# A change to a kernel

A Trainium2 kernel in raw Bass. Each change is traced through the code before it is run; then its result is given, and at the end why.

## The inputs

From the reference program:

~~~python
D_MODEL = 1024
BATCH = 1
SEQ = 256
DEPTH = 2
HEAD_DIM = 64
NA_HEADS = 8
DIFF_HEADS = 4
GQA_Q_HEADS = 8
GQA_KV_HEADS = 2
BRANCH_WIDTH = 512
N_BRANCHES = 3
D_FF = 2816
GRID_W = 64
NA_WIN_ROWS = 8
NA_WIN_COLS = 16
WINDOW = 128
BLOCK = 128
T5_BUCKETS = 32
T5_MAX_DIST = 128
T5_HEADS = DIFF_HEADS + GQA_Q_HEADS
NEG_INF = -1e30
EPS = 1e-6
PROJ_SPLITS = (
    NA_HEADS * HEAD_DIM, NA_HEADS * HEAD_DIM, NA_HEADS * HEAD_DIM,
    DIFF_HEADS * 2 * HEAD_DIM, DIFF_HEADS * 2 * HEAD_DIM, DIFF_HEADS * 2 * HEAD_DIM,
    GQA_Q_HEADS * HEAD_DIM, GQA_KV_HEADS * HEAD_DIM, GQA_KV_HEADS * HEAD_DIM,
)
W_IN_COLS = sum(PROJ_SPLITS)
PROJ_OFFSETS = tuple(sum(PROJ_SPLITS[:i + 1]) for i in range(len(PROJ_SPLITS) - 1))
DEPTH_2 = 1
CTX_LEN = 256
ATTN_HEADS = 8
ATTN_KV_HEADS = 2
GQA_GROUP = ATTN_HEADS // ATTN_KV_HEADS
RET_HEADS = 4
RET_QK_DIM = 64
RET_V_DIM = 128
ATTN_WIDTH = ATTN_HEADS * HEAD_DIM
RET_WIDTH = RET_HEADS * RET_V_DIM
PROJ_DIM = sum(PROJ_SIZES)
def setup_inputs(seed=0):
    out = dict(first_inputs(seed))
    for name, value in second_inputs(seed + 1).items():
        if name != "x":
            out[name + "_2"] = value
    return out
def setup_inputs(seed=0):
    import zlib
    import numpy as np
    out = dict(_drawn_inputs(seed))
    spreads = {}
    factors = {'b_gate': 8.0,
     'na_rpb': 3.671,
     'diff_subln_g': 3.543,
     'gqa_sink': 8.0,
     'b_ada_2': 5.007,
     'norm1_g_2': 3.627,
     'attn_q_norm_2': 8.0,
     'attn_k_norm_2': 8.0,
     'ret_gn_g_2': 5.542,
     'ret_gn_b_2': 8.0,
     'norm2_g_2': 3.077,
     'moe_b_grp_2': 8.0,
     'moe_b_exp_2': 7.673}
    for name, (base, spread) in spreads.items():
        noise = np.random.default_rng([zlib.crc32(name.encode()), seed]).standard_normal(out[name].shape)
        drawn = base * np.exp(spread * noise) if base else spread * noise
        out[name] = jnp.asarray(drawn.astype(out[name].dtype))
    for name, factor in factors.items():
        out[name] = (out[name] * factor).astype(out[name].dtype)
    return out
~~~

## The kernel

This version passes the check below. Parts that the changes do not touch are left out, as marked.

~~~python
import math
from contextlib import ExitStack
import numpy as np
import concourse.bass as bass
from concourse import mybir
ALU = mybir.AluOpType
ACT = mybir.ActivationFunctionType
F32 = mybir.dt.float32
FR = mybir.dt.float32r
U32 = mybir.dt.uint32
I32 = mybir.dt.int32
AX = mybir.AxisListType
P = 128
T = 256
TT = T // P
D = 1024
KD = D // P
DEPTH = 2
FF_BLOCKS = 2816 // 256
BR = 3
HD = 64
NA_H, DIFF_H, GQA_H = 8, 4, 8
NEG = -1e30
EPS = 1e-6
NA_ROWS = 7
NA_RUN = 5 * P + 64
# ... lines 27 to 40 left out
PIECE = 1024
WORK = 4
CONST = {}
# ... lines 44 to 54 stand in the diff
                       ("q_gain", 106, 1), ("k_gain", 107, 1),
                       ("c", 128, 8), ("c_ctx", 136, 8), ("b_ada", 144, 48), ("norm1", 192, 8),
                       ("norm2", 200, 8), ("final2", 208, 8), ("gn_g", 216, 4), ("gn_b", 220, 4)):
    VEC[_name] = (_at, _n)
VEC_A, VEC_B = 108, 96
def constants():
    c = np.zeros((P, CONST_N + 2 * P), np.float32)
    def put(name, a):
        at, n = CONST[name]
        c[:a.shape[0], at:at + n] = a
# ... lines 65 to 81 left out
    put("rope_turn", turn)
    blk = np.zeros((P, P), np.float32)
    blk[:64, :64] = 1.0
    blk[64:, 64:] = 1.0
    put("head_ones", blk)
# ... lines 87 to 92 stand in the diff
    first = np.array([8, 12, 16, 23, 32, 46, 64, 91])
    large = 7 + np.sum(n[:, None] >= first[None], axis=1)
    bucket = np.where(rel > 0, 16, 0) + np.where(n < 8, n, large)
    put("bucket", (np.arange(32)[:, None] == bucket[None]).astype(np.float32))
    window = np.zeros((12, 512), np.float32)
    window[4:, n > 128] = NEG
    put("window", window)
# ... lines 100 to 105 stand in the diff
        plan.extend([(kind, key, c, 0), (kind, key, c, 1)])
    def ffn(key):
        for b in range(FF_BLOCKS + 1):
            if b < FF_BLOCKS:
                add("ffn_gate", key, b)
                add("ffn_up", key, b)
            if b:
                add("ffn_down", key, b - 1)
    for l in range(DEPTH):
        ffn((l, 0))
        for c in range(15):
            add("w_in", l, c)
        for s in range(36):
            if s < 24:
                plan.append(("w_gate", l, s // 2, s % 2))
            j = s - 12
            if 0 <= j < 24 and j % 2 == 0:
                plan.append(("w_branch", l, j // 2, 0))
# ... lines 124 to 131 stand in the diff
    for b in range(BLOCKS):
        for t in range(2):
            add("moe_gate", b, t)
            add("moe_up", b, t)
    return plan
SPLIT = ("ffn_gate", "ffn_up", "ffn_down", "w_in", "w_gate", "moe_gate", "moe_up")
# ... lines 138 to 148 left out
    def step(self, k=1):
        self.n += k
        return self.n - 1
def build(nc, I, out):
    ctx = ExitStack()
    with ctx:
        def sb(name, shape, dt=F32):
            return ctx.enter_context(nc.sbuf_tensor(name, shape, dt))
        def ev(name):
            return ctx.enter_context(nc.semaphore(name))
        ps = ctx.enter_context(nc.psum_tensor("ps", [P, 8, 512], F32))
# ... lines 160 to 162 left out
        xT = sb("xT", [P, KD, T])
# ... lines 164 to 166 left out
        rs = sb("rs", [P, T])
# ... lines 168 to 182 left out
        table = sb("table", [32, 12])
        dec = sb("dec", [P, 8])
        dect = sb("dect", [P, 8])
# ... lines 186 to 192 stand in the diff
        rb = sb("rb", [P, 36])
        LG = sb("LG", [P, 2, 8])
# ... lines 195 to 197 left out
        Wd = sb("Wd", [P, TT, EXPERTS])
# ... lines 199 to 204 left out
        hl = sb("hl", [P, KD, T], FR)
        def zone(*wanted):
            with ExitStack() as place_of:
                return [place_of.enter_context(nc.sbuf_tensor(*w)) for w in wanted]
        V, QK, yT, gT, Z, T5, S, PT, hh = zone(
# ... lines 210 to 216 stand in the diff
            place, slot, blocks, scan, first, W_extra = zone(
            ("h2h", [P, TT, D], FR), ("h2l", [P, TT, D], FR), ("XT", [P, 2, 2, KD * P], FR),
            ("Sel", [P, 2, TT, P], FR), ("Sel_a", [P, TT, P], F32), ("SelW", [P, 2, TT, P], F32),
            ("SelW_a", [P, TT, P], F32), ("SelT", [P, 2, T], F32),
# ... lines 221 to 228 left out
        R = flat(QK[:, :, :]).rearrange("p (h n) -> p h n", h=NA_H)
        xtok = flat(hT[:, :, :]).rearrange("p (a n) -> p a n", a=TT)
        ctok = flat(yT[:, 0:8, :]).rearrange("p (a n) -> p a n", a=TT)
        otok = flat(mT[:, :, :]).rearrange("p (a n) -> p a n", a=TT)
        vrow = PT[:, 0, 0:256].rearrange("p (a n) -> p a n", a=2)
        padt = PT[:, 0, 256:384]
# ... lines 235 to 240 stand in the diff
        VA = flat(V[:, :, :])[:, 0:512].rearrange("p (a n) -> p a n", a=4)
        raw = flat(Z[:, :, :]).rearrange("p (a n) -> p a n", a=6)
        tmpD = flat(mT[:, :, :])[:, 0:512]
        earlier, slot_no = moe_const[:, 0:P], moe_const[:, P:2 * P]
        def const(name, rows=P):
            at, n = CONST[name]
            return C[0:rows, at:at + n]
        def col(name, k=0):
            return vec[:, VEC[name][0] + k:VEC[name][0] + k + 1]
        def cols(name):
            at, n = VEC[name]
            return vec[:, at:at + n]
# ... lines 253 to 259 stand in the diff
        raw_loaded = [ev(f"raw_loaded{i}") for i in range(RAW)]
        high_ready = ev("high_ready")
# ... lines 262 to 267 left out
        work_ready = ev("work_ready")
        work_free = ev("work_free")
        acc_ready = ev("acc_ready")
# ... lines 271 to 280 left out
        m_ready = ev("merged_ready")
# ... lines 282 to 285 left out
        act_setup = ev("act_setup")
# ... lines 287 to 302 left out
        route = ev("route_ready")
        last_ready = ev("last_results_ready")
# ... lines 305 to 310 stand in the diff
        plain_no = {i: n for n, i in enumerate(i for i in range(len(plan)) if i not in split_no)}
        moe_first = next(n for n, i in enumerate(split_at) if plan[i][0] == "moe_gate")
# ... lines 313 to 331 left out
        def piece_source(kind, key, c, half):
# ... lines 333 to 336 left out
            if kind == "w_branch":
                return I["w_branch"][key, c // 4].rearrange("(k p) n -> p k n", p=P)[:, :, (c % 4) * 256:(c % 4 + 1) * 256]
            if kind in ("ffn_gate", "ffn_up"):
                w = I["ffn_w_gate" if kind == "ffn_gate" else "ffn_w_up"][key[0], key[1]]
            elif kind in ("moe_gate", "moe_up"):
# ... lines 342 to 355 stand in the diff
            rows(0, 0, 48, I["norm_g"].rearrange("l i (k p) -> (l i k) p", p=P))
            rows(0, 48, 8, I["final_g"].rearrange("(k p) -> k p", p=P))
            rows(0, 56, 48, I["b_gate"].rearrange("l (k p) -> (l k) p", p=P))
            rows(0, 104, 2, I["diff_subln_g"])
            for half in range(2):
                sp.dma_start(vrow[106:107, 0, half * 64:half * 64 + 64], I["attn_q_norm_2"]).then_inc(loads, 16)
                sp.dma_start(vrow[107:108, 0, half * 64:half * 64 + 64], I["attn_k_norm_2"]).then_inc(loads, 16)
# ... lines 363 to 370 left out
            sp.dma_start(table[:, :], I["rel_bias_table"]).then_inc(loads, 16)
            def spread(dst, src, n):
                row = bass.AP(tensor=src.tensor, offset=0, ap=[[0, P], [1, n]])
                sp.dma_start(dst, row).then_inc(loads, 16)
            spread(sink[:, :], I["gqa_sink"], 16)
            spread(lamrow, I["diff_lambda"], 512)
            spread(dec[:, 0:4], I["ret_decay_fwd_2"], 4)
            spread(dec[:, 4:8], I["ret_decay_bwd_2"], 4)
            spread(rb[:, 0:4], I["moe_b_grp_2"], 4)
# ... lines 380 to 388 stand in the diff
                        else:
                            sp.wait_ge(plain_used, plain_no[i - RAW] + 1)
                    if kind == "moe_gate" and c == 0 and half == 0:
                        expert = sp.value_load(expert_of[0:1, key:key + 1], min_val=0, max_val=EXPERTS - 1)
                    src = piece_source(kind, expert if kind in ("moe_gate", "moe_up") else key, c, half)
                    dst = W[:, i % RAW, :].rearrange("p (k n) -> p k n", k=src.shape[1])
                    sp.dma_start(dst, src).then_inc(raw_loaded[i % RAW], 16)
                    if kind == "moe_up" and c == 1 and half == 1:
                        w = I["moe_w_down_2"][0, bass.ds(expert, 1)].rearrange("o (k p) n -> p (o k) n", p=P)
                        for k in range(HIDDEN):
                            d = key * HIDDEN + k
                            if d >= DOWN:
                                sp.wait_ge(down_used, d - DOWN + 1)
                            sp.dma_start(WD[:, d % DOWN:d % DOWN + 1, :], w[:, k:k + 1, :])\
# ... lines 403 to 409 stand in the diff
            stream(0, RAW)
            sp.wait_ge(pad_ready, due(pad_ready))
            for l in range(DEPTH):
                for h in range(NA_H):
                    at = (l * NA_H + h) * NA_ROWS
                    sp.dma_start(padt[at:at + NA_ROWS, 48:79], I["na_rpb"][l, h, 4:11, :]).then_inc(pad_load, 16)
            stream(RAW, moe_at)
            sp.wait_ge(table_ready, 1)
# ... lines 418 to 420 left out
            for j in range(4):
                sp.wait_ge(otile, due(otile))
                tt, q = j // 2, j % 2
                sp.dma_start(out[0, tt * P:(tt + 1) * P, q * 512:(q + 1) * 512],
                                        otok[:, tt, q * 512:(q + 1) * 512]).then_inc(stored, 16)
            sp.wait_ge(stored, due(stored, 64))
        @block.tensor
# ... lines 428 to 434 stand in the diff
                    ins.then_inc(then, 1)
# ... lines 436 to 441 stand in the diff
                elif st["down"]:
                    ins.then_inc(down_used, st["down"])
                    st["down"] = 0
                return ins
            def mm3(o, stat, mov, start, stop, then=None):
                mm(o, stat[0], mov[0], start, False)
                mm(o, stat[0], mov[1], False, False)
                mm(o, stat[1], mov[0], False, stop, then=then)
            def begin():
                if turns.n >= WORK:
                    pe.wait_ge(work_free, turns.n - WORK + 1)
                return ps[:, turns.bank(), :]
            def dve_did(n):
                pe.wait_ge(work_free, n + 1)
            def take(kind):
                i = st["taken"]
                assert plan[i][0] == kind, (plan[i], kind)
                st["taken"] += 1
                if i in split_no:
                    n = split_no[i]
                    pe.wait_ge(low_ready, n + 1)
                    return split_place(n)[0:2]
                pe.wait_ge(raw_loaded[i % RAW], 16 * (i // RAW + 1))
                return W[:, i % RAW, :]
            def done_pair(n=1):
                st["pairs"] += n
            def done_plain(n=1):
                st["plain"] += n
            def at(w, a, n=P):
# ... lines 471 to 476 stand in the diff
                    if k % 2 == 0:
                        pe.wait_ge(sq_ready, due(sq_ready))
                    mm(bank[:, 0:T], ones[:, :], mT[:, k, :], k == 0, k == KD - 1,
                       then=work_ready if k == KD - 1 else None)
                turns.step()
            def two_tiles(kind, bank, h_wait=False, then=None):
                for half in range(2):
                    w = take(kind)
                    for f in range(2):
                        for j in range(4):
                            k = 4 * half + j
                            if h_wait and f == 0:
                                pe.wait_ge(h_ready, due(h_ready))
# ... lines 490 to 502 stand in the diff
                        for f in range(2):
                            w = take("ffn_down")
                            hid = at((hid_h[:, c % 2, :], hid_l[:, c % 2, :]), f * T, T)
                            for n in range(KD):
                                end = c == FF_BLOCKS - 1 and f == 1
                                mm3(ps[:, n // 2, (n % 2) * T:(n % 2 + 1) * T], at(w, n * P), hid,
                                    c == 0 and f == 0 and n % 2 == 0, end,
                                    then=acc_ready if end and n == KD - 1 else None)
                            done_pair()
            pe.wait_ge(loads, LOADED)
# ... lines 513 to 515 left out
            nc.tensor.transpose(bank[:, 128:128 + VEC_B], vrow[0:VEC_B, 1, :],
                                               ident[0:VEC_B, 0:VEC_B]).then_inc(work_ready, 1)
            turns.step()
            pe.wait_ge(xload, due(xload, 16))
            for b in range(4):
                bank = begin()
                for f in range(2):
                    for tt in range(TT):
                        k = 2 * b + f
                        ins = nc.tensor.transpose(bank[:, f * T + tt * P:f * T + (tt + 1) * P],
                                                  xtok[:, tt, k * P:(k + 1) * P], ident)
# ... lines 527 to 537 stand in the diff
                    for h in range(12):
                        bank = begin()
                        mm(bank[:, 0:384], anti, R5[:, h, :], True, True, then=work_ready)
# ... lines 541 to 543 left out
                for h in range(NA_H):
                    bank = begin()
                    src = R[:, h, 0:640].rearrange("p (a n) -> p a n", n=P)[:, :, 0:64]
# ... lines 547 to 550 left out
                for c in range(15):
                    bank = begin()
                    if c not in (4, 5, 10, 11, 14):
                        two_tiles("w_in", bank, h_wait=c == 0, then=work_ready)
# ... lines 555 to 571 left out
                for s in range(36):
                    if s < 24:
# ... lines 574 to 592 left out
                        for f in range(2):
                            for j in range(4):
                                last = i % 2 == 1 and j == 3
# ... lines 596 to 617 left out
                    if 0 <= u < 24:
                        pe.wait_ge(p_ready, due(p_ready))
                        if u // 8 != 1 or u % 2 == 1:
# ... lines 621 to 625 left out
                            ins.then_inc(work_ready, 1)
# ... lines 627 to 650 left out
                for c in range(4):
                    for half in range(2):
                        w = take("w_o")
                        for f in range(2):
                            for j in range(4):
                                k = 4 * half + j
                                if c == 0 and f == 0:
                                    pe.wait_ge(m_ready, due(m_ready))
                                mm(ps[:, c, f * T:(f + 1) * T], w[:, j * 256 + f * P:j * 256 + (f + 1) * P],
                                   mT[:, k, :], half + f + j == 0, k == KD - 1,
# ... lines 661 to 694 stand in the diff
                for f in range(2):
                    for tt in range(TT):
                        k = 2 * b + f
                        ins = nc.tensor.transpose(bank[:, f * T + tt * P:f * T + (tt + 1) * P],
# ... lines 699 to 708 stand in the diff
                for half, w in enumerate(ws):
                    for j in range(4):
                        k = 4 * half + j
                        end = k == KD - 1
# ... lines 713 to 752 left out
            for s in range(18):
# ... lines 754 to 769 left out
                if 0 <= u < 16:
# ... lines 771 to 774 left out
                    ins.then_inc(work_ready, 1)
# ... lines 776 to 800 left out
            for half in range(2):
                if half == 0:
                    dve_did(pv_idx[15])
                for c in range(4):
                    w = take("w_out2")
                    for f in range(2):
                        for j in range(4):
                            k = 4 * half + j
                            if half and c == 0 and f == 0:
                                pe.wait_ge(m_ready, due(m_ready))
# ... lines 811 to 815 left out
            pe.wait_ge(h_ready, due(h_ready, KD))
            bank = begin()
            for tt in range(TT):
                for k in range(KD):
                    last = tt == TT - 1 and k == KD - 1
# ... lines 821 to 823 left out
            for j in range(4):
# ... lines 825 to 828 left out
                ins.then_inc(work_ready, 1)
# ... lines 830 to 842 left out
            def gather(pair):
                pe.wait_ge(sel_ready, due(sel_ready))
                for g in range(4):
# ... lines 846 to 852 left out
                    last = turns.step()
                return last
            def turn_selection(pair):
# ... lines 856 to 858 left out
                ins.then_inc(work_ready, 1)
# ... lines 860 to 927 left out
            pe.wait_ge(h_ready, due(h_ready, KD))
# ... lines 929 to 936 left out
        def _(act):
            due = Due()
            turns = Turns()
            st = {"split": 0, "used": 0}
            def look():
                act.wait_ge(work_ready, turns.n + 1)
                return ps[:, turns.bank(), :]
            def halves(ahead=AHEAD, free=0):
                while may_split(st["split"], st["used"], ahead, free):
# ... lines 946 to 948 left out
                    high, _, before = split_place(n)
                    if before >= 0:
                        act.wait_ge(pair_used, before + 1)
                    nc.scalar.activation(high, W[:, i % RAW, :], ACT.Copy).then_inc(high_ready, 1)
                    st["split"] += 1
# ... lines 954 to 960 stand in the diff
                if split:
                    halves(free=2)
                if last:
                    act.wait_ge(last_ready, 1)
# ... lines 965 to 970 stand in the diff
                for k in range(KD):
                    act.wait_ge(norm_f, due(norm_f))
                    nc.scalar.activation(hh[:, k, :], mT[:, k, :], ACT.Copy).then_inc(norm_h, 1)
            def ffn():
                for b in range(FF_BLOCKS):
                    used(2)
                    bank = look()
                    nc.scalar.activation(sg[:, b % 2, :], bank, ACT.Silu).then_inc(sg_ready, 1)
# ... lines 979 to 986 stand in the diff
                    first = (l * NA_H * NA_ROWS + half) * P
                    src = bass.AP(tensor=na_scr.tensor, offset=first, ap=[[1, 64], [NA_ROWS * P, NA_H], [1, NA_RUN]])
                    act.dma_start(R[half * 64:half * 64 + 64, :, :], src).then_inc(r_load, 16)
            def store_bias_rows():
# ... lines 991 to 995 left out
                src = bass.AP(tensor=t5_scr.tensor, offset=0, ap=[[1, P], [512, 12], [1, 3 * P]])
                act.dma_start(R5, src).then_inc(r_load, 16)
# ... lines 998 to 1000 left out
            nc.scalar.activation(dect[:, :], dect[:, :], ACT.Exp).then_inc(act_setup, 1)
            act.wait_ge(act_setup, due(act_setup))
            nc.scalar.activation(lf[:, :], dect[:, :], ACT.Ln, bias=1.0).then_inc(act_setup, 1)
            turns.step()
            act.wait_ge(work_free, 1)
            nc.scalar.activation(sc_[:, :, 0], cols("c"), ACT.Silu)
            nc.scalar.activation(sc_[:, :, 1], cols("c_ctx"), ACT.Silu).then_inc(act_setup, 1)
            turns.step(4)
            turns.step()
            for l in range(DEPTH):
# ... lines 1011 to 1020 left out
                for c in range(15):
                    used(2)
                    act.wait_ge(work_ready, turns.n + 1)
                    turns.step()
                for s in range(36):
                    if s < 24:
# ... lines 1027 to 1030 left out
                        if s >= 16:
                            h = s - 16
                            for q in range(TT):
                                nc.scalar.activation(es[:, b, q:q + 1], sink[:, l * 8 + h:l * 8 + h + 1], ACT.Exp,
                                                     bias=nm[:, b, q:q + 1])
                        for q in range(TT):
                            ins = nc.scalar.activation(S[:, b, q * T:(q + 1) * T], S[:, b, q * T:(q + 1) * T], ACT.Exp,
                                                       bias=nm[:, b, q:q + 1], accum_out=sm[:, b, q:q + 1])
# ... lines 1039 to 1055 left out
                    if s == 18:
                        act.wait_ge(work_free, turns.n)
                        nc.scalar.activation(QK[:, 0:4, :], yT[:, 4:8, :], ACT.Square).then_inc(sq_ready, 1)
                        for j in range(2):
                            bank = look()
                            nc.scalar.activation(QK[:, 4 + 2 * j:6 + 2 * j, :], bank[:, 0:512], ACT.Sqrt,
                                                         bias=eps[:, :], scale=1.0 / P).then_inc(rms, 1)
                            turns.step()
                norm(xT, split=True)
                if l + 1 < DEPTH:
# ... lines 1066 to 1078 stand in the diff
            def square(piece):
                n = 512 if piece in (0, 1) else 256
                evac_wait(idx[piece])
                nc.scalar.activation(S[:, piece % 2, 0:n], raw[:, piece, 0:n], ACT.Square).then_inc(sq_ready, 1)
            def side(kind, piece):
                if kind == "ss":
# ... lines 1085 to 1101 left out
            def decay(h):
# ... lines 1103 to 1106 left out
                nc.scalar.activation(tmpD.rearrange("p (a t) -> p a t", a=2), dist, ACT.Exp,
                                     bias=lf256[:, 4 + h:5 + h], scale=dect[:, 4 + h:5 + h])
# ... lines 1109 to 1125 left out
            for j in range(2):
                act.wait_ge(work_free, turns.n - 1 + j)
                nc.scalar.activation(mT[:, 4 + 2 * j:6 + 2 * j, :], mT[:, 2 * j:2 * j + 2, :], ACT.Square).then_inc(sq_ready, 1)
            for j in range(2):
                bank = look()
                nc.scalar.activation(S[:, j, :], bank[:, 0:512], ACT.Sqrt, bias=eps[:, :], scale=1.0 / P).then_inc(rms, 1)
# ... lines 1132 to 1134 left out
            for tt in range(TT):
# ... lines 1136 to 1138 left out
                nc.scalar.activation(rt[:, 8 * tt + 2, 1:2], rt[:, 8 * tt + 5, 1:2], ACT.Exp,
                                                 bias=rt[:, 8 * tt + 1, 1:2]).then_inc(route_e, 1)
# ... lines 1141 to 1166 left out
        def _(dve):
            due = Due()
            turns = Turns()
            st = {"split": 0, "used": 0}
            v = nc.vector
            def take():
                dve.wait_ge(work_ready, turns.n + 1)
                return ps[:, turns.bank(), :]
            def give(ins):
                ins.then_inc(work_free, 1)
                return turns.step()
            def given():
                dve.wait_ge(work_free, turns.n)
            def link(ins):
                ins.then_inc(order, 1)
                dve.wait_ge(order, due(order))
            def rests(ahead=AHEAD, free=0):
                while may_split(st["split"], st["used"], ahead, free):
# ... lines 1185 to 1187 left out
                    high, low, _ = split_place(n)
# ... lines 1189 to 1207 left out
            def norm(src, dst, gain, shift=None, pairs=False, last=False):
                if last:
                    dve.wait_ge(rms, due(rms))
                    v.reciprocal(rstd[:, :], rs[:, :]).then_inc(last_norm, 1)
                    dve.wait_ge(last_norm, 1)
                else:
                    take()
                    dve.wait_ge(rms, due(rms))
                    give(v.reciprocal(rstd[:, :], rs[:, :]))
                    given()
                for k in range(KD):
                    ins = v.scalar_tensor_tensor(out=dst[:, k, :], in0=src[:, k, :], scalar=gain(k), in1=rstd[:, :],
                                                 op0=ALU.mult, op1=ALU.mult)
                    if shift is None:
                        if not pairs:
                            ins.then_inc(h_ready, 1)
                        elif k % 2 == 1:
                            ins.then_inc(x_tiles, 1)
                if shift is not None:
                    link(ins)
                    for k in range(KD):
                        v.tensor_scalar(dst[:, k, :], dst[:, k, :], shift(k), None, ALU.add).then_inc(h_ready, 1)
            def residual(scale, waited=False):
                if not waited:
                    dve.wait_ge(acc_ready, due(acc_ready))
                for b in range(4):
                    x2 = flat(xT[:, 2 * b:2 * b + 2, :])
                    if scale is None or isinstance(scale, float):
                        v.scalar_tensor_tensor(out=x2, in0=ps[:, b, :], scalar=scale, in1=x2,
                                                           op0=ALU.mult, op1=ALU.add).then_inc(x_tiles, 1)
                    else:
                        for f in range(2):
                            k = 2 * b + f
                            ins = v.scalar_tensor_tensor(out=xT[:, k, :], in0=ps[:, b, f * T:(f + 1) * T],
# ... lines 1242 to 1248 stand in the diff
                    dve.wait_ge(sg_ready, due(sg_ready))
                    turns.step()
                    used(2)
                    up = take()
                    v.tensor_tensor(hid_f[:, b % 2, :], sg[:, b % 2, :], up, ALU.mult).then_inc(work_free, 1)
                    give(v.tensor_tensor(hid_h[:, b % 2, :], sg[:, b % 2, :], up, ALU.mult))
# ... lines 1255 to 1263 stand in the diff
            v.memset(ones[:, :], 1.0).then_inc(setup, 1)
            dve.wait_ge(loads, LOADED)
# ... lines 1266 to 1292 left out
            dve.wait_ge(act_setup, due(act_setup, 2))
# ... lines 1294 to 1296 left out
            for l in range(DEPTH):
                link(v.tensor_tensor(neglam[:, l:l + 1], lamt[:, 4 + 2 * l + 1:4 + 2 * l + 2],
                                     lamt[:, 4 + 2 * l:4 + 2 * l + 1], ALU.subtract))
                link(v.tensor_tensor(neglam[:, l:l + 1], neglam[:, l:l + 1], const("lam_init")[:, l:l + 1],
# ... lines 1301 to 1307 stand in the diff
                    for h in range(12):
                        bank = take()
                        give(v.tensor_copy(T5[:, h, :], bank[:, 0:384]))
                for h in range(NA_H):
                    bank = take()
                    mask = const("na_mask").rearrange("p (a n) -> p a n", a=1).to_broadcast([P, 6, 64])
# ... lines 1314 to 1330 left out
                for s in range(36):
                    if s < 24:
                        branch, i, b = s // 8, s % 8, s % 4
                        bank = take()
                        bias = Z[:, i, :] if branch == 0 else T5[:, i // 2 if branch == 1 else 4 + i, :]
# ... lines 1336 to 1346 left out
                    if 0 <= j < 24:
# ... lines 1348 to 1352 left out
                        else:
# ... lines 1354 to 1356 left out
                            if branch == 2:
                                ins.then_inc(m_ready, 1)
                                dve.wait_ge(m_ready, due(m_ready))
# ... lines 1360 to 1385 left out
                    if s < 24:
# ... lines 1387 to 1404 left out
                        if s % 2 == 1:
                            dve.wait_ge(gate_ready, due(gate_ready))
                            g = flat(gT[:, (branch % 2) * 8 + i - 1:(branch % 2) * 8 + i + 1, :])
# ... lines 1408 to 1419 stand in the diff
                give(v.reciprocal(rstd[:, :], rs[:, :]))
# ... lines 1421 to 1442 stand in the diff
            link(ins)
            for i, h in enumerate((hT, hcT)):
                for k in range(KD):
                    v.tensor_scalar(h[:, k, :], h[:, k, :], G1[:, i, k:k + 1], MOD[:, k, i:i + 1],
                                    ALU.mult, ALU.add).then_inc(h_ready, 1)
            def both(dst, swapped, src):
# ... lines 1449 to 1520 left out
            for s in range(18):
# ... lines 1522 to 1525 left out
                if s < 16:
# ... lines 1527 to 1533 left out
                    v.tensor_scalar(S[:, b, :], S[:, b, :], rc[:, b, 0:1], None, ALU.mult).then_inc(p_ready, 1)
# ... lines 1535 to 1549 left out
            dve.wait_ge(acc_ready, due(acc_ready, 4))
            for j in range(2):
                v.tensor_copy(mT[:, 2 * j:2 * j + 2, :], ps[:, 2 * j:2 * j + 2, 0:T]).then_inc(gn_ready, 1)
# ... lines 1553 to 1557 left out
            for j in range(2):
# ... lines 1559 to 1567 left out
                for h in (2 * j, 2 * j + 1):
                    v.tensor_tensor(yT[:, 4 + h, :], mT[:, h, :], QK[:, 14 + h, :], ALU.mult).then_inc(m_ready, 1)
# ... lines 1570 to 1682 left out
            def experts(first, last):
# ... lines 1684 to 1707 left out
                dve.wait_ge(acc_ready, due(acc_ready))
# ... lines 1709 to 1711 left out
            residual(lambda k: MOD[:, 40 + k, 0:1], waited=True)
            norm(xT, hT, lambda k: col("final2", k), last=True)
            for j in range(4):
                tt, q = j // 2, j % 2
                dve.wait_ge(last_ready, j + 2)
                v.tensor_copy(otok[:, tt, q * 512:(q + 1) * 512], ps[:, WORK + (j + 1) % WORK, :]).then_inc(otile, 1)
        @block.gpsimd
        def _(pool):
# ... lines 1720 to 1740 left out
~~~

## The check

Each version is built for the chip and then run in the instruction-level simulator with its race detector on. The run must end, and the outputs must be finite and agree with the reference within bounds. A version can fail by a data race, a semaphore race, a deadlock, NaN or inf, wrong values, a read of memory that it has not written, or a refusal by the build. The simulator fills memory that was never written with NaN and refuses most reads of bytes that still belong to an earlier tile.

## Change 1, to the kernel above

~~~diff
--- before.py
+++ after.py
@@ -44,11 +44,11 @@
 _at = 0
 for _name, _n in (("ident", P), ("anti", P), ("na_mask", 64), ("rope_cos", T), ("rope_sin", T),
                   ("rope_turn", P), ("head_ones", P), ("distance", 2 * T), ("iota8", 8),
-                  ("lam_init", 2), ("bucket", 512), ("window", 512)):
+                  ("lam_init", 2), ("ada_sum", 2), ("bucket", 512), ("window", 512)):
     CONST[_name] = (_at, _n)
     _at += _n
 CONST_N = _at
-CONST_KEPT = CONST_N - 512
+CONST_KEPT = CONST_N - 1024
 CONST_MOE = CONST_N
 VEC = {}
 for _name, _at, _n in (("norm_g", 0, 48), ("final_g", 48, 8), ("b_gate", 56, 48), ("subln", 104, 2),
@@ -87,6 +87,7 @@
     j = np.arange(P)[:, None, None] + P * np.arange(2)[None, :, None]
     put("distance", (t[None, None, :] - j).astype(np.float32).reshape(P, 2 * T))
     put("iota8", np.tile(np.arange(8, dtype=np.float32), (P, 1)))
+    put("ada_sum", (np.arange(P)[:, None] % 32 == np.arange(2)[None]).astype(np.float32))
     put("lam_init", np.tile(np.array([0.8 - 0.6 * math.exp(-0.3 * l) for l in range(2)], np.float32), (P, 1)))
     rel = np.arange(512) - 255
     n = np.abs(rel)
@@ -100,6 +101,10 @@
     c[:, CONST_MOE:CONST_MOE + P] = np.arange(P)[:, None] < np.arange(P)[None]
     c[:, CONST_MOE + P:] = np.arange(P)[None]
     return c
+ADA_UNITS = 24
+ADA_PER_FFN = 6
+def ada_unit(l, i, b):
+    return (2 * l + i) * ADA_PER_FFN + b // 2 if b % 2 == 0 else None
 def stream_plan():
     plan = []
     def add(kind, key, c):
@@ -124,8 +129,6 @@
         for c in range(4):
             add("w_o", l, c)
         ffn((l, 1))
-    for c in range(24):
-        add("w_ada", 0, c)
     for c in range(9):
         add("w_in2", 0, c)
     plan.extend(("w_out2", 0, c, half) for half in range(2) for c in range(4))
@@ -186,7 +189,7 @@
         lf = sb("lf", [P, 8])
         lf256 = sb("lf256", [P, 8])
         MOD = sb("MOD", [P, 48, 2])
-        sc_ = sb("sc_", [P, 8, 2])
+        sc_ = sb("sc_", [P, 8, 32])
         G1 = sb("G1", [P, 3, 8])
         qg = sb("qg", [P, 1])
         WR = sb("WR", [P, KD, 36])
@@ -210,7 +213,9 @@
             ("V", [P, TT, 1152], F32), ("QK", [P, 22, T], F32), ("yT", [P, 12, T], F32), ("gT", [P, 16, T], F32),
             ("Z", [P, NA_H, 6 * 64], F32), ("T5", [P, 12, 3 * P], F32), ("S", [P, 4, 2 * T], F32),
             ("PT", [P, 2, 2 * T], F32), ("hh", [P, KD, T], FR))
-        R5 = zone(("V_and_QK", [P, TT * 1152 + 22 * T], F32), ("R5", [P, 12, 3 * P], F32))[1][:, :, :]
+        _, R5, ada_w = zone(("V_and_QK", [P, TT * 1152 + 22 * T], F32), ("R5", [P, 12, 3 * P], F32),
+                            ("ada_w", [P, 4, PIECE], F32))
+        R5 = R5[:, :, :]
         hid_h, hid_l = zone(("hid_h", [P, 2, 2 * T], FR), ("hid_l", [P, 2, 2 * T], FR))
         hT = zone(("gap", [P, ZONE // 4], F32), ("hT", [P, KD, T], F32))[1]
         h2h, h2l, XT, Sel, Sel_a, SelW, SelW_a, SelT, hidE, sgE, guE, fold, yS, WD, \
@@ -235,6 +240,8 @@
         lamrow = S[:, 0, :]
         lamprod = S[:, 1, 0:256]
         t5row = S[0:12, 2, :]
+        bucket = S[0:32, 3, :]
+        ada_row = PT[:, 1, :].rearrange("p (a n) -> p a n", a=2)
         cT, hcT = gT[:, 0:8, :], gT[:, 8:16, :]
         Dm = gT[:, :, :].rearrange("p (h k) t -> p h k t", h=4)
         VR = flat(T5[:, :, :])[:, 0:2048].rearrange("p (a n) -> p a n", a=4)
@@ -253,7 +260,7 @@
         ident, anti = const("ident"), const("anti")
         na_scr = nc.dram_tensor("na_scr", (DEPTH * NA_H * NA_ROWS, P), F32, kind="Internal").ap()
         t5_scr = nc.dram_tensor("t5_scr", (12, 512), F32, kind="Internal").ap()
-        LOADED = 16 * 27
+        LOADED = 16 * 28
         loads = ev("setup_loads")
         xload = ev("x_load")
         cload = ev("ctx_load")
@@ -305,6 +312,8 @@
         last_norm = ev("last_norm_factor_ready")
         otile = ev("out_tile_ready")
         stored = ev("out_stored")
+        ada_loaded = [ev(f"ada_loaded{i}") for i in range(2)]
+        ada_used = ev("ada_used")
         plan = stream_plan()
         split_at = [i for i, piece in enumerate(plan) if piece[0] in SPLIT]
         split_no = {i: n for n, i in enumerate(split_at)}
@@ -342,14 +351,15 @@
                 w = I["moe_w_gate_2" if kind == "moe_gate" else "moe_w_up_2"][0, bass.ds(key, 1)]
                 return w.rearrange("o (k p) n -> p (o k) n", p=P)[:, 4 * half:4 * half + 4, c * 256:(c + 1) * 256]
             else:
-                w = {"w_in": I["w_in"], "w_gate": I["w_gate"], "w_o": I["w_o"], "w_ada": I["w_ada_2"],
+                w = {"w_in": I["w_in"], "w_gate": I["w_gate"], "w_o": I["w_o"],
                      "w_in2": I["w_in_2"], "w_out2": I["w_out_2"]}[kind][key]
             return w.rearrange("(k p) n -> p k n", p=P)[:, 4 * half:4 * half + 4, c * 256:(c + 1) * 256]
         @block.sync
         def _(sp):
             due = Due()
             sp.dma_start(C[:, :], I["consts"][:, 0:CONST_KEPT]).then_inc(loads, 16)
-            sp.dma_start(PT[0:12, 1, :], I["consts"][0:12, CONST_KEPT:CONST_N]).then_inc(loads, 16)
+            sp.dma_start(PT[0:12, 1, :], I["consts"][0:12, CONST_KEPT + 512:CONST_N]).then_inc(loads, 16)
+            sp.dma_start(bucket, I["consts"][0:32, CONST_KEPT:CONST_KEPT + 512]).then_inc(loads, 16)
             sp.dma_start(xtok, I["x"][0].rearrange("(a p) n -> p a n", p=P)).then_inc(xload, 16)
             def rows(tile, at, n, src):
                 sp.dma_start(vrow[at:at + n, tile, :], src).then_inc(loads, 16)
@@ -380,9 +390,20 @@
             spread(rb[:, 4:36], I["moe_b_exp_2"], 32)
             sp.dma_start(WR[:, :, 0:4], I["moe_w_grp_2"][0].rearrange("(k p) n -> p k n", p=P)).then_inc(loads, 16)
             sp.dma_start(WR[:, :, 4:36], I["moe_w_exp_2"][0].rearrange("(k p) n -> p k n", p=P)).then_inc(loads, 16)
+            def load_ada(u):
+                if u >= 2:
+                    sp.wait_ge(ada_used, u - 1)
+                if u in (ADA_PER_FFN, 3 * ADA_PER_FFN):
+                    sp.wait_ge(m_ready, KD * (u // (2 * ADA_PER_FFN) + 1))
+                w = I["w_ada_2"][0].rearrange("(k p) n -> p k n", p=P)
+                for half in range(2):
+                    sp.dma_start(ada_w[:, u % 2 * 2 + half, :].rearrange("p (k n) -> p k n", k=4),
+                                 w[:, 4 * half:4 * half + 4, u * 256:(u + 1) * 256]).then_inc(ada_loaded[u % 2], 16)
             def stream(first, last):
                 for i in range(first, last):
                     kind, key, c, half = plan[i]
+                    if kind == "ffn_gate" and half == 0 and ada_unit(*key, c) is not None:
+                        load_ada(ada_unit(*key, c))
                     if i >= RAW:
                         if i - RAW in split_no:
                             sp.wait_ge(low_ready, split_no[i - RAW] + 1)
@@ -403,7 +424,7 @@
                                 .then_inc(down_loaded[d % DOWN], 16)
                     if plan[i] == ("w_in2", 0, 0, 0):
                         sp.dma_start(moe_const[:, :], I["consts"][:, CONST_MOE:]).then_inc(moe_load, 16)
-                    if plan[i] == ("w_ada", 0, 2, 0):
+                    if plan[i] == ("ffn_gate", (1, 1), 3, 0):
                         sp.dma_start(ctok, I["ctx_2"][0].rearrange("(a p) n -> p a n", p=P)).then_inc(cload, 16)
             moe_at = plan.index(("moe_gate", 0, 0, 0))
             rest_at = plan.index(("moe_gate", COMMON, 0, 0))
@@ -428,7 +449,7 @@
         def _(pe):
             due = Due()
             turns = Turns()
-            st = {"taken": 0, "pairs": 0, "plain": 0, "down": 0}
+            st = {"taken": 0, "pairs": 0, "ada": 0, "plain": 0, "down": 0}
             def mm(o, lhsT, rhs, start, stop, then=None, **kw):
                 ins = nc.tensor.matmul(o, lhsT, rhs, start=start, stop=stop, skip_group_check=True, **kw)
                 if then is not None:
@@ -436,6 +457,9 @@
                 elif st["pairs"]:
                     ins.then_inc(pair_used, st["pairs"])
                     st["pairs"] = 0
+                elif st["ada"]:
+                    ins.then_inc(ada_used, st["ada"])
+                    st["ada"] = 0
                 elif st["plain"]:
                     ins.then_inc(plain_used, st["plain"])
                     st["plain"] = 0
@@ -471,6 +495,24 @@
                 return w[0][:, a:a + n], w[1][:, a:a + n]
             def h_at(k, a=0, n=T):
                 return hh[:, k, a:a + n], hl[:, k, a:a + n]
+            ada_turn = {}
+            def ada_rows(u):
+                bank = begin()
+                pe.wait_ge(ada_loaded[u % 2], 32 * (u // 2 + 1))
+                for half in range(2):
+                    for j in range(4):
+                        mm(bank[32 * j:32 * j + 32, 0:256], sc_[:, 4 * half + j, :],
+                           ada_w[:, u % 2 * 2 + half, j * 256:(j + 1) * 256], half == 0, half == 1,
+                           then=work_ready if half and j == 3 else None)
+                st["ada"] += 1
+                ada_turn[u] = turns.step()
+            def ada_columns(u):
+                dve_did(ada_turn[u])
+                bank = begin()
+                for f in range(2):
+                    mm(bank[:, 2 * f:2 * f + 2], ada_row[:, u % 2, f * P:(f + 1) * P], const("ada_sum"),
+                       f == 0, f == 1, then=work_ready if f else None)
+                turns.step()
             def norm():
                 bank = begin()
                 for k in range(KD):
@@ -490,13 +532,17 @@
                             mm3(bank[:, f * T:(f + 1) * T], at(w, j * 256 + f * P), h_at(k),
                                 half + f + j == 0, k == KD - 1, then=then if f and k == KD - 1 else None)
                     done_pair()
-            def ffn():
+            def ffn(l, i):
                 for b in range(FF_BLOCKS + 1):
                     if b < FF_BLOCKS:
                         two_tiles("ffn_gate", begin(), h_wait=b == 0, then=work_ready)
                         turns.step()
                         two_tiles("ffn_up", begin(), then=work_ready)
                         turns.step()
+                    if b % 2 == 0:
+                        ada_rows(ada_unit(l, i, b))
+                    else:
+                        ada_columns(ada_unit(l, i, b - 1))
                     if b:
                         c = b - 1
                         pe.wait_ge(hid_ready, due(hid_ready))
@@ -527,11 +573,12 @@
                 ins.then_inc(work_ready, 1)
                 turns.step()
             bank = begin()
-            mm(bank[0:12, 0:512], table[:, :], const("bucket", 32), True, True, then=work_ready)
+            mm(bank[0:12, 0:512], table[:, :], bucket, True, True, then=work_ready)
             turns.step()
+            pe.wait_ge(act_setup, due(act_setup, 3))
             for l in range(DEPTH):
                 norm()
-                ffn()
+                ffn(l, 0)
                 norm()
                 if l == 0:
                     pe.wait_ge(r_load, due(r_load, 16 + 32))
@@ -661,34 +708,8 @@
                                    then=acc_ready if c == 3 and f and k == KD - 1 else None)
                         done_plain()
                 norm()
-                ffn()
-            pe.wait_ge(act_setup, due(act_setup, 3))
-            ada_idx = {}
-            def ada_columns(m):
-                dve_did(ada_idx[m])
-                for f in range(4):
-                    n = 4 * m + f
-                    mm(ps[:, 0, 2 * n:2 * n + 2], S[0:2, m % 2, f * P:(f + 1) * P], ident[0:2, 0:2],
-                       n == 0, n == 47, then=acc_ready if n == 47 else None)
-            def ada(first, last):
-                for m in range(first, last):
-                    bank = begin()
-                    for c in range(2):
-                        for half in range(2):
-                            w = take("w_ada")
-                            for j in range(4):
-                                k = 4 * half + j
-                                mm(bank[0:2, c * 256:(c + 1) * 256], sc_[:, k, :], w[:, j * 256:(j + 1) * 256],
-                                   c + k == 0, k == KD - 1, then=work_ready if c and k == KD - 1 else None)
-                            done_plain()
-                    ada_idx[m] = turns.step()
-                    if m:
-                        ada_columns(m - 1)
-            ada(0, 2)
+                ffn(l, 1)
             norm()
-            ada(2, 4)
-            norm()
-            ada(4, 5)
             pe.wait_ge(cload, due(cload, 16))
             for b in range(4):
                 bank = begin()
@@ -699,10 +720,8 @@
                                                   ctok[:, tt, k * P:(k + 1) * P], ident)
                 ins.then_inc(work_ready, 1)
                 turns.step()
-            ada(5, 6)
             norm()
-            ada(6, 12)
-            ada_columns(11)
+            norm()
             idx = {}
             h_got, hc_got = [False], [False]
             def product(ws, src, bank, g, got):
@@ -954,7 +973,7 @@
             def used(n):
                 st["used"] += n
                 halves()
-            def norm(src, split=False, last=False):
+            def norm(src, split=False, last=False, rs_free=0):
                 for b in range(4):
                     act.wait_ge(x_tiles, due(x_tiles))
                     nc.scalar.activation(mT[:, 2 * b:2 * b + 2, :], src[:, 2 * b:2 * b + 2, :], ACT.Square).then_inc(sq_ready, 1)
@@ -965,6 +984,8 @@
                     bank = ps[:, WORK, :]
                 else:
                     bank = look()
+                if rs_free:
+                    act.wait_ge(work_free, rs_free)
                 nc.scalar.activation(rs[:, :], bank[:, 0:T], ACT.Sqrt, bias=eps[:, :], scale=1.0 / D).then_inc(rms, 1)
                 turns.step()
             def round_norm():
@@ -979,8 +1000,10 @@
                     turns.step()
                     used(2)
                     turns.step()
+                    turns.step()
                     if b:
                         used(2)
+                turns.step()
                 used(2)
             def load_na_bias(l):
                 for half in range(2):
@@ -1066,13 +1089,10 @@
                     load_na_bias(l + 1)
                 round_norm()
                 ffn()
-            turns.step(2)
             norm(xT)
-            turns.step(2)
+            turns.step(4)
             norm(xT)
-            turns.step(6)
-            norm(cT)
-            turns.step(6)
+            norm(cT, rs_free=turns.n)
             def evac_wait(n):
                 act.wait_ge(work_free, n + 1)
             idx = {}
@@ -1242,7 +1262,15 @@
                                                          scalar=scale(k), in1=xT[:, k, :],
                                                          op0=ALU.mult, op1=ALU.add)
                         ins.then_inc(x_tiles, 1)
-            def ffn():
+            def ada_rows(u):
+                bank = take()
+                give(v.tensor_copy(ada_row[:, u % 2, :], bank[:, 0:256]))
+            def ada_columns(u):
+                bank = take()
+                bias = cols("b_ada")[:, 2 * u:2 * u + 2].rearrange("p (a n) -> p a n", n=1).to_broadcast([P, 2, 2])
+                give(v.tensor_tensor(MOD[:, 2 * u:2 * u + 2, :], bank[:, 0:4].rearrange("p (a n) -> p a n", n=2),
+                                     bias, ALU.add))
+            def ffn(l, i):
                 for b in range(FF_BLOCKS):
                     used(2)
                     take()
@@ -1255,9 +1283,15 @@
                     given()
                     v.tensor_tensor(hid_l[:, b % 2, :], hid_f[:, b % 2, :], hid_h[:, b % 2, :].bitcast(F32),
                                     ALU.subtract).then_inc(hid_ready, 1)
+                    if b % 2 == 0:
+                        ada_rows(ada_unit(l, i, b))
+                    else:
+                        ada_columns(ada_unit(l, i, b - 1))
                     if b:
                         used(2)
+                ada_columns(ada_unit(l, i, FF_BLOCKS - 1))
                 used(2)
+            v.memset(sc_[:, :, :], 0.0)
             link(v.memset(padt, 0.0))
             v.memset(eps[:, :], EPS).then_inc(pad_ready, 1)
             v.memset(LG[:, :, :], -3e38)
@@ -1301,7 +1335,7 @@
                                      ALU.subtract))
             for l in range(DEPTH):
                 split_norm(lambda k: col("norm_g", l * 24 + k))
-                ffn()
+                ffn(l, 0)
                 residual(0.5)
                 split_norm(lambda k: col("norm_g", l * 24 + 8 + k))
                 if l == 0:
@@ -1408,12 +1442,8 @@
                             link(v.tensor_scalar(g, g, 0.5, 0.5, ALU.mult, ALU.add))
                 residual(1.0)
                 split_norm(lambda k: col("norm_g", l * 24 + 16 + k))
-                ffn()
+                ffn(l, 1)
                 residual(0.5)
-            def ada_rows(first, last):
-                for m in range(first, last):
-                    bank = take()
-                    give(v.tensor_copy(S[0:2, m % 2, :], bank[0:2, :]))
             def scaled(src, dst):
                 take()
                 dve.wait_ge(rms, due(rms))
@@ -1421,22 +1451,14 @@
                 given()
                 factor = rstd[:, :].rearrange("p (a t) -> p a t", a=1).to_broadcast([P, KD, T])
                 return v.tensor_tensor(dst, src, factor, ALU.mult)
-            ada_rows(0, 2)
             norm(xT, xT, lambda k: col("final_g", k), pairs=True)
-            ada_rows(2, 4)
-            scaled(xT[:, :, :], hT[:, :, :])
-            ada_rows(4, 5)
             for b in range(4):
                 bank = take()
                 give(v.tensor_copy(flat(cT[:, 2 * b:2 * b + 2, :]), bank))
                 given()
                 v.tensor_copy(rt[:, 0, b:b + 1], eps[:, :]).then_inc(x_tiles, 1)
-            ada_rows(5, 6)
+            link(scaled(xT[:, :, :], hT[:, :, :]))
             link(scaled(cT, hcT))
-            ada_rows(6, 12)
-            dve.wait_ge(acc_ready, due(acc_ready))
-            ada = cols("b_ada").rearrange("p (a n) -> p a n", n=1).to_broadcast([P, 48, 2])
-            link(v.tensor_tensor(MOD[:, :, :], ps[:, 0, 0:96].rearrange("p (a n) -> p a n", n=2), ada, ALU.add))
             for i, (a, which, gains) in enumerate(((8, 0, "norm1"), (8, 1, "norm1"), (32, 0, "norm2"))):
                 ins = v.scalar_tensor_tensor(out=G1[:, i, :], in0=MOD[:, a:a + 8, which], scalar=1.0, in1=cols(gains),
                                              op0=ALU.add, op1=ALU.mult)
~~~

### Trace

1. The diff in order:
- Constants: adds `ada_sum` (2 columns), drops `bucket` from the kept part of C; `CONST_KEPT = CONST_N - 1024`.
- Plan: `ada_unit` numbers units; 24 `w_ada` pieces leave the W ring.
- Buffers: `sc_` becomes [P,8,32]; `ada_w` follows R5 in the overlay; `bucket = S[0:32,3,:]`; `ada_row = PT[:,1,:]`; LOADED 28; three semaphores.
- SP: a bucket load, `load_ada`, ctx load moved to `("ffn_gate", (1, 1), 3, 0)`.
- PE: `ada_used` increments, `ada_rows`/`ada_columns` inside ffn, earlier `act_setup` wait, old `ada` removed, norms regrouped.
- ACT: extra turn steps, `rs_free`.
- DVE: ada evacuations, memset of `sc_`, MOD written per unit, `scaled(xT)` moved and linked.

2. Constants. The order ends `ada_sum`, `bucket`, `window`. C takes columns up to CONST_N-1024, so it holds `ada_sum`. The bucket slice is the next 512 and the window slice the last 512. One DMA more on `loads` gives 28. PE waits `LOADED` before the table matmul, so `bucket` is written first. `lamrow`, `lamprod` and `t5row` use S[:,0], S[:,1] and S[0:12,2], apart from S[:,3].

3. Does the row product compute the right thing? For each j, `bank[32*j:32*j+32, 0:256]` sums k=j and k=4+j. Start comes at half 0 in each quadrant; the Trainium skill's PSUM page says `first_mm` clears the bank only on the quadrants written, so the four groups do not disturb each other. Output starts 0/32/64/96 with operands at partition 0 are legal column tiles. Columns 2 to 31 of `sc_` are zero, so all 128 partitions read by the copy are written and finite.
In `ada_columns`, out[m,n] is the sum of ada_row[p, f*128+m] where p%32==n: the four partials. The f=1 matmul has no start, but f=0 cleared the bank's bits, so columns 2:4 are overwritten. DVE writes MOD[:,2u:2u+2,:] from bank[:,0:4] as 2f+n, with one PSUM input. 24 units of 256 cover 6144 columns.

4. Is `sc_` initialised in order? DVE issues `v.memset(sc_)`, then `link(v.memset(padt, 0.0))`. ACT waits `work_free` 1, given after that, then writes columns 0 and 1 and brings `act_setup` to 3. PE waits 3 before the first norm. That third increment needs only the first evacuation, by DVE, of the bank whose transposes PE issued earlier, so the earlier wait forms no printed cycle.

5. What does `ada_w` overlap? V plus QK is 31744 bytes, R5 ends at 50176, `ada_w` at 66560. yT is 31744-44032, gT 44032-60416, Z 60416-72704. So `ada_w` covers gT[6:16] and half of Z; T5, S, PT and the hid buffers (0-8192) are clear.
Units 0-5 load before gT and Z are first written for layer 0. Later writes of Z follow DVE's take of the last unit's bank. For units 6 and 18 SP waits m_ready 8 and 16. The increments they count are those of branch 2, eight per layer as w_o's eight waits show; they follow DVE's reads of Z and gT. Unit 12 follows an ffn, where gT and Z are idle. These accesses are ordered.

6. Can a slot be overwritten early? Unit u waits `ada_used >= u-1`, meaning unit u-2 was read. `ada_loaded[u % 2]` reaches 32(u//2+1) when both halves landed; the next pair on that semaphore is held back by `ada_used`, so its increments cannot fill the count.
`ada_row` slot u%2 is rewritten at u+2, after DVE took the columns bank of u. PE reads it after `dve_did(ada_turn[u])`. Its first write follows DVE's `loads` wait, so the window DMA has landed; the window's reader is among the lines left out.

7. Could SP stall for ever? At b=0, `st["ada"]` becomes 1 after the rows; the first matmul of gate b=1 has no `then` and pairs are already flushed by the rows' first matmul, so it increments. Unit 2 is issued before gate c=4 and needs 1: met. At b=10 unit 5 is flushed by the down matmuls. Unit 6 needs 5, unit 7 needs 6, unit 12 needs 11: all from earlier work.
Does the m_ready wait block pieces that ACT or DVE split ahead? Fourteen plain pieces (six w_branch, eight w_o) separate the last w_gate from ffn_gate. Splitting resumes visibly in `norm(xT, split=True)`, behind `x_tiles` from the residual after w_o, hence after m_ready 8. `may_split`, AHEAD and RAW are left out, so an earlier split across this point stays unjudged.

8. Turn counts in ffn. PE: 11 blocks of 3, plus columns at b=11, 34. ACT: three steps per block and one after, 34. DVE: gate, up, ada per block and a last columns, 34. Middle block b=5: turns 15, 16, 17; columns of the unit with rows at turn 14. PE waits work_free 15, given by DVE at the end of block 4, which needs nothing later from PE. The last unit's rows are at turn 32, its columns at 33.

9. The tail. PE: norm T0, transposes T1-T4, norms T5 and T6. ACT: norm, step 4, norm, norm. DVE: norm, four copies, two `scaled`. All seven. x_tiles arrive as four residual, four normalised xT, four cT.
May ACT square cT into mT while PE still reads xT's squares? ACT's look at T5 waits for PE's last read first. May the third Sqrt overwrite `rs`? `rs_free` equals T6, so T0..T5 are freed, including DVE's reciprocal. `rstd` is safe: `link(scaled(xT...))` completes first.

10. Removed waits. The old acc_ready increment at n==47 and its DVE wait both go, so the counts still match. MOD's last write is a `give`, and later `given()` calls cover it before G1. The ctx load into yT comes after SP's m_ready 16, so the branch matmuls are done reading; cT's writes to gT follow the last ada reads.

11. No fault follows from the printed lines. The riskiest access is the `ada_w` DMA over gT and Z, closed by `sp.wait_ge(m_ready, KD * (u // (2 * ADA_PER_FFN) + 1))`; the remaining doubt is the unseen split look-ahead at that wait. The forecast is that the version will pass.

Verdict before the run: it passes the check (chance of passing: 78 in 100).

### Result

The version passed the check. It also gave the right result on a Trainium2 chip.

## Why change 1 passed

A near version failed with a data race:

~~~text
RaceCondition: Single-core race (core 0)
WRITE(rs) without proper synchronization with prior op READ(rs) which is DVE instruction #1350, but this WRITE is only synchronized with DVE instructions through #1349.
Prior Instruction I-25767 : DVE Reciprocal wait:S[rms_ready]>=12 out=[dt.float32@rstd_set:[[256, 128], [1, 256]]] in=[dt.float32@rs_set:[[256, 128], [1, 256]]]  update:S[work_free]++1
Current Instruction I-21912 : ACT Activation wait:S[work_ready]>=393 out=[dt.float32@rs_set:[[256, 128], [1, 256]]] in=[dt.float32@ps_set+2048:[[4096, 128], [1, 256]], dt.float32@eps_set:[[1, 128], [1, 1]], 0.0009765625, 0] func=ActivationFunctionType.Sqrt  update:S[rms_ready]++1
~~~

From that version to this one:

~~~diff
--- before.py
+++ after.py
@@ -974,5 +974,5 @@
                 st["used"] += n
                 halves()
-            def norm(src, split=False, last=False):
+            def norm(src, split=False, last=False, rs_free=0):
                 for b in range(4):
                     act.wait_ge(x_tiles, due(x_tiles))
@@ -985,4 +985,6 @@
                 else:
                     bank = look()
+                if rs_free:
+                    act.wait_ge(work_free, rs_free)
                 nc.scalar.activation(rs[:, :], bank[:, 0:T], ACT.Sqrt, bias=eps[:, :], scale=1.0 / D).then_inc(rms, 1)
                 turns.step()
@@ -1091,5 +1093,5 @@
             turns.step(4)
             norm(xT)
-            norm(cT)
+            norm(cT, rs_free=turns.n)
             def evac_wait(n):
                 act.wait_ge(work_free, n + 1)
@@ -1456,5 +1458,5 @@
                 given()
                 v.tensor_copy(rt[:, 0, b:b + 1], eps[:, :]).then_inc(x_tiles, 1)
-            scaled(xT[:, :, :], hT[:, :, :])
+            link(scaled(xT[:, :, :], hT[:, :, :]))
             link(scaled(cT, hcT))
             for i, (a, which, gains) in enumerate(((8, 0, "norm1"), (8, 1, "norm1"), (32, 0, "norm2"))):
~~~

The easiest place to break is `rs`. ACT writes it with `Sqrt`; DVE reads it with `reciprocal`. In the old order the four cT copies that raise `x_tiles` came after `scaled(xT...)`, which calls `given()`. ACT's wait for `x_tiles` before squaring cT therefore covered the earlier reciprocal. The change issues those copies before `link(scaled(xT[:, :, :], hT[:, :, :]))`, so `x_tiles` no longer covers it. PE's `begin()` trails by `WORK`, so `work_ready` does not either.

The message shows this gap. The DVE Reciprocal waiting `rms_ready>=12` is the one in `scaled(xT...)`: five increments per layer give 10, the final-gain norm makes 11, and the next norm 12. ACT's `Sqrt` waiting `work_ready>=393` is `norm(cT)`. ACT was ordered only through DVE #1349 (likely the last `x_tiles` copy); the read is #1350.

`act.wait_ge(work_free, rs_free)` with `rs_free=turns.n` closes it: the turn number is 392, and the 392nd `work_free` is that reciprocal's own increment. The deciding rule comes from the code and the message: a rewrite by another engine needs a wait that covers the last reader. The added `link` orders the use of `rstd`; the message does not name it.

The trace in hindsight. The forecast was right. Step 9 decided it: it asked whether the third Sqrt could overwrite `rs` and closed that with `rs_free`, the wait whose absence the near version's run reports. Its seven-turn count and its T6 value hold. Step 1 is false in one number: "24 `w_ada` pieces leave the W ring"; `add` appends two halves for each of 24 columns, so 48 leave. That does not affect the verdict. Step 6 left the window's reader and step 7 the split look-ahead on omitted lines; step 5 in part assumed where Z and gT are last read. The pass settles these doubts for the simulator, and the correct chip result agrees with it.

To carry over. When a change moves the instructions whose semaphore a producer waits on ahead of the last read of a shared buffer, recheck that the producer's next write still waits for an increment that covers that read.
